# A change to a kernel

A Trainium2 kernel in Tile for eight cores. Each change is traced through the code before it is run; then its result is given, and at the end why.

## The inputs

From the reference program:

~~~python
D_MODEL = 1024
BATCH = 1
SEQ = 256
DEPTH = 2
HEAD_DIM = 64
D_MIX = D_MODEL
DN_HEADS = 6
DN_WIDTH = DN_HEADS * HEAD_DIM
FX_HEADS = 6
FX_WIDTH = FX_HEADS * HEAD_DIM
POOL_GROUPS = 4
POOL_WIDTH = D_MIX - DN_WIDTH - FX_WIDTH
POOL_GROUP_DIM = POOL_WIDTH // POOL_GROUPS
POOL_WINDOWS = (2, 4, 8, 16)
CONV_WIDTH = 4
DN_CHUNK = 64
FX_BLOCK = 128
D_FF = 2816
N_EXPERTS = 8
TOP_K = 2
D_FF_EXPERT = 1536
N_DENSE = (DEPTH + 1) // 2
N_MOE = DEPTH // 2
EPS = 1e-6
N_IN = 4 * DN_WIDTH + 2 * DN_HEADS + 3 * FX_WIDTH + FX_HEADS + POOL_WIDTH
kernel_name = 'hybrid_deltanet_fox_pool_moe'
F32 = jnp.float32
_drawn_inputs = setup_float32
def setup_float32(seed: int = 0) -> dict:
    key = jax.random.key(0)
    ks = list(jax.random.split(key, 32))
    counter = [0]
    def nk():
        counter[0] += 1
        return ks[counter[0] - 1]
    def nrm(shape, scale):
        return scale * jax.random.normal(nk(), shape, F32)
    def gain(shape):
        return 1.0 + nrm(shape, 0.05)
    L = DEPTH
    x = nrm((BATCH, SEQ, D_MODEL), 1.0)
    norm1 = gain((L, D_MODEL))
    w_in = nrm((L, D_MODEL, N_IN), D_MODEL ** -0.5)
    dn_conv = nrm((L, CONV_WIDTH, 3 * DN_WIDTH), CONV_WIDTH ** -0.5)
    dn_a_log = jnp.log(jax.random.uniform(nk(), (L, DN_HEADS), F32, 1.0, 16.0))
    dt0 = jnp.exp(jax.random.uniform(nk(), (L, DN_HEADS), F32, math.log(1e-3), math.log(1e-1)))
    dn_dt_bias = dt0 + jnp.log(-jnp.expm1(-dt0))
    dn_onorm = gain((L, HEAD_DIM))
    fx_qnorm = gain((L, HEAD_DIM))
    fx_knorm = gain((L, HEAD_DIM))
    fx_f_bias = 2.0 + nrm((L, FX_HEADS), 0.5)
    pool_w = nrm((L, POOL_GROUPS, POOL_GROUP_DIM, POOL_GROUP_DIM), POOL_GROUP_DIM ** -0.5)
    pool_scale = 1.0 + nrm((L, POOL_WIDTH), 0.1)
    w_out = nrm((L, D_MIX, D_MODEL), 0.5 * D_MIX ** -0.5)
    norm2 = gain((L, D_MODEL))
    ffn_gate = nrm((N_DENSE, D_MODEL, D_FF), D_MODEL ** -0.5)
    ffn_up = nrm((N_DENSE, D_MODEL, D_FF), D_MODEL ** -0.5)
    ffn_down = nrm((N_DENSE, D_FF, D_MODEL), 0.5 * D_FF ** -0.5)
    router = nrm((N_MOE, D_MODEL, N_EXPERTS), D_MODEL ** -0.5)
    moe_gate = nrm((N_MOE, N_EXPERTS, D_MODEL, D_FF_EXPERT), D_MODEL ** -0.5)
    moe_up = nrm((N_MOE, N_EXPERTS, D_MODEL, D_FF_EXPERT), D_MODEL ** -0.5)
    moe_down = nrm((N_MOE, N_EXPERTS, D_FF_EXPERT, D_MODEL), 0.5 * D_FF_EXPERT ** -0.5)
    return {'x': x, 'norm1': norm1, 'w_in': w_in, 'dn_conv': dn_conv, 'dn_a_log': dn_a_log,
            'dn_dt_bias': dn_dt_bias, 'dn_onorm': dn_onorm, 'fx_qnorm': fx_qnorm, 'fx_knorm': fx_knorm,
            'fx_f_bias': fx_f_bias, 'pool_w': pool_w, 'pool_scale': pool_scale, 'w_out': w_out,
            'norm2': norm2, 'ffn_gate': ffn_gate, 'ffn_up': ffn_up, 'ffn_down': ffn_down,
            'router': router, 'moe_gate': moe_gate, 'moe_up': moe_up, 'moe_down': moe_down}
def setup_float32(seed=0):
    import zlib
    import numpy as np
    out = dict(_drawn_inputs(seed))
    spreads = {}
    factors = {'fx_qnorm': 3.781, 'fx_knorm': 3.669}
    for name, (base, spread) in spreads.items():
        noise = np.random.default_rng([zlib.crc32(name.encode()), seed]).standard_normal(out[name].shape)
        drawn = base * np.exp(spread * noise) if base else spread * noise
        out[name] = __import__('jax').numpy.asarray(drawn.astype(out[name].dtype))
    for name, factor in factors.items():
        out[name] = (out[name] * factor).astype(out[name].dtype)
    return out
def setup_inputs():
    return {k: jnp.asarray(v).astype(jnp.bfloat16) for k, v in setup_float32(0).items()}
~~~

## The kernel

This version passes the check below. Parts that the changes do not touch are left out, as marked.

~~~python
import contextlib
import concourse.bass as bass
from concourse import mybir
F32 = mybir.dt.float32
BF = mybir.dt.bfloat16
I32 = mybir.dt.int32
AF = mybir.ActivationFunctionType
OP = mybir.AluOpType
AX = mybir.AxisListType
ET = mybir.EngineType
GROUPS = [list(range(8))]
AX8 = ("core_a", "core_b", "hbm")
EPS = 1e-6
NEG = -1.0e30
CLAMP = 40.0
LNEXP = "natural_log_exp_and_others"
def input_shard_spec():
    return {
        "w_out": (None, None, AX8),
        "ffn_gate": (None, None, AX8),
        "ffn_up": (None, None, AX8),
        "ffn_down": (None, AX8, None),
        "router": (None, AX8, None),
        "moe_gate": (None, AX8, None, None),
        "moe_up": (None, AX8, None, None),
        "moe_down": (None, AX8, None, None),
    }
def kernel(tc, ins, outs):
    nc = tc.nc
    with (
        tc.sbuf_pool(name="const", bufs=1) as cp,
        tc.sbuf_pool(name="work", bufs=1) as wp,
        tc.psum_pool(name="psum", bufs=2) as pp,
        nc.allow_low_precision("bf16 operands with fp32 accumulation"),
    ):
        with tc.manual_schedule(engines={ET.PE, ET.Activation, ET.DVE, ET.Pool}):
            _body(tc, nc, ins, outs[0], cp, wp, pp)
def _body(tc, nc, ins, out, cp, wp, pp):
    V, A, G, PE, SP = nc.vector, nc.scalar, nc.gpsimd, nc.tensor, nc.sync
    mm = PE.matmul
    def ct(shape, dt, name):
        return cp.tile(shape, dt, name=name)
    def wt(shape, dt, name, bufs=1):
        return wp.tile(shape, dt, name=name, tag=name, bufs=bufs)
    def ps(tag, shape, dt=F32):
        return pp.tile(shape, dt, name="ps_" + tag, tag=tag)
    TAGS = ("pj", "c0", "c1", "fx")
    def rng(v, lo, hi):
        return nc.s_assert_within(v, lo, hi, skip_runtime_bounds_check_because="function of the core index in range(8)")
    def off(eng):
        pid = eng.partition_id()
        is6 = rng(eng.snap((pid * 43) >> 8), 0, 1)
        is7 = rng(eng.snap((pid + 1) >> 3), 0, 1)
        h = rng(eng.snap(pid - is6 - is7), 0, 5)
        return pid, is6, is7, h
    def spin(n, rhs=None, tag="pj"):
        w = 512 if rhs is None else 256
        p = ps(tag, [128, 512])
        for i in range(n):
            mm(p[:, 0:w], lhsT=warm[:, 0:128], rhs=warm[:] if rhs is None else rhs,
               start=True, stop=True)
    warm = ct([128, 512], BF, "warm")
# ... lines 63 to 65 left out
    A.dma_start(out=stg0[:], in_=ins["norm1"][0].rearrange("(k p) -> k p", p=128))
    A.preload_act_table_set(LNEXP)
    xtok = cp.tile([128, 2, 1024], BF, name="xtok", tag="ag", bufs=3)
# ... lines 69 to 72 left out
    for l in range(2):
        W3.append(cp.tile([128, 8, 3, 128], BF, name=f"W3_{l}", tag=f"W3_{l}"))
# ... lines 75 to 77 left out
    def load_wab(l, e):
        e.dma_start(out=wab[:, l, :, 0:12], in_=wv[l][:, :, 1536:1548])
        e.dma_start(out=wab[:, l, :, 12:18], in_=wv[l][:, :, 2700:2706])
    load_wab(0, A)
    pb3 = ct([70, 3, 12], BF, "pb3")
    def load_pb3():
      for j, nm in enumerate(("dn_dt_bias", "dn_a_log", "fx_f_bias")):
        SP.dma_start(out=pb3[64:70, j, :], in_=ins[nm].rearrange("l h -> (l h)").unsqueeze(0).to_broadcast([6, 12]))
    pid, is6, is7, h = off(SP)
    def load_w3(l, b):
        if b == 0:
            o1 = h * 64 + is6 * (2706 - 320) + is7 * 128
            o2 = h * 64 + 1548 + is6 * (2770 - 1868) + is7 * 128
        else:
            o1 = h * 64 + 384 * b
            o2 = h * 64 + 1548 + 384 * b
        SP.dma_start(out=W3[l][:, :, b, 0:64], in_=wv[l][:, :, bass.ds(rng(SP.snap(o1), 0, 2898), 64)])
        SP.dma_start(out=W3[l][:, :, b, 64:128], in_=wv[l][:, :, bass.ds(rng(SP.snap(o2), 0, 2898), 64)])
    def load_w4(l):
        SP.dma_start(out=W4[l][:, :, 0:64], in_=wv[l][:, :, bass.ds(h * 64 + 1152, 64)])
# ... lines 98 to 120 left out
    def load_wo(l):
        wo = ins["w_out"][l]
        SP.dma_start(out=Wo[0:64, l, 0:6, :], in_=wo[0:384, :].rearrange("(k p) c -> p k c", p=64))
        SP.dma_start(out=Wo[64:128, l, 0:6, :], in_=wo[384:768, :].rearrange("(k p) c -> p k c", p=64))
        SP.dma_start(out=Wo[:, l, 6:8, :], in_=wo[768:1024, :].rearrange("(k p) c -> p k c", p=128))
# ... lines 126 to 144 left out
    def load_moe(k):
        SP.dma_start(out=Mg[:, k:k + 2, :], in_=mg[:, k:k + 2, :])
        SP.dma_start(out=Mu[:, k:k + 2, :], in_=mu[:, k:k + 2, :])
    load_moe(0)
    def load_moe_mid():
        V.memset(Mg[0:1, 2:6:2, 0:1], 0.0)
        V.memset(Mu[0:1, 2:6:2, 0:1], 0.0)
        load_moe(2)
        load_moe(4)
    def load_moe_rest():
        V.memset(Mg[0:1, 6, 0:1], 0.0)
        V.memset(Mu[0:1, 6, 0:1], 0.0)
        V.memset(Md[0:1, 0:12:4, 0:1], 0.0)
        load_moe(6)
        for k in range(0, 12, 4):
            SP.dma_start(out=Md[:, k:k + 4, :], in_=md[:, k:k + 4, :])
# ... lines 161 to 167 left out
    R = slice(64, 70)
    clampt = ct([128, 1], F32, "clampt")
# ... lines 170 to 172 left out
    G.affine_select(out=e6[R, :], in_=e6[R, :], pattern=[[-1, 6]], compare_op=OP.is_equal,
                    fill=0.0, base=0, channel_multiplier=1)
    keep = ct([70, 256], BF, "keep")
    G.memset(keep[R, :], 1.0)
    TLF = ct([128, 128], F32, "TLF")
    xrow = ct([128, 3, 256], F32, "xrow")
    bcol = ct([128, 1], F32, "bcol")
    G.memset(bcol[:], 0.0)
    for t in (TLF,):
        G.memset(t[:], 0.0)
        G.memset(t[R, :], 1.0)
    onesr = ct([128, 128], F32, "onesr")
    G.memset(onesr[:], 1.0 / (16 * 1024))
    tab = ct([128, 4, 8], F32, "tab")
    G.memset(tab[:], 0.0)
    G.memset(tab[:, 0, 0:6], 1.0)
    G.memset(tab[64:128, 1, :], 1.0)
# ... lines 190 to 203 left out
    ident = ct([128, 128], BF, "ident")
# ... lines 205 to 209 left out
    mF = ct([128, 128], BF, "mF")
# ... lines 211 to 216 left out
    def ecol(i):
        return e6[R, i:i + 1]
    rc_ = ct([70, 16], F32, "rc_")
    def rcol(i):
        return rc_[R, i:i + 1]
# ... lines 222 to 240 left out
    V.tensor_scalar(nhsel[:], hsel, -0.5, None, OP.mult)
    def rsqrt(o, i, scale=1.0, post=-0.5):
        A.activation(o, i, AF.Ln, bias=epst[0:o.shape[0], :], scale=scale)
        A.activation(o, o, AF.Exp, scale=post)
    xT0 = cp.tile([128, 8, 256], BF, name="xT0", tag="ag", bufs=3)
    gT = ct([128, 8], F32, "gT")
    pg0 = ps("pj", [128, 8], BF)
    PE.transpose(pg0[:], stg0[:], ident[0:8, 0:8])
    V.tensor_copy(gT[:], pg0[:])
    junk = cp.tile([128, 8, 128], BF, name="junk", tag="agh", bufs=4)
# ... lines 251 to 266 left out
    def w4_cols(l):
        for j, (c0, s0) in enumerate(((hv, 0), (hv + 6, 1), (hv + 12, 2))):
            V.tensor_copy(W4[l][:, :, 64 + s0:70:3], wab[:, l, :, bass.ds(c0, 1)].to_broadcast([128, 8, 2]))
# ... lines 270 to 274 left out
    pr0 = ps("fx", [128, 256])
# ... lines 276 to 279 left out
    def first_r():
        return r0
# ... lines 282 to 295 left out
    def rscales():
        for l in range(2):
            V.tensor_scalar(rcol(13 + l), ea[R, l:l + 1], ecol(0), None, OP.mult)
            V.tensor_scalar(rcol(11 + l), rcol(13 + l), -1.0, None, OP.mult)
            V.tensor_scalar(rcol(6 + l), ea[R, l:l + 1], ecol(3), -1.0, OP.mult, OP.mult)
            V.tensor_tensor(rcol(6 + l), rcol(6 + l), fb[R, :], OP.add)
# ... lines 302 to 314 left out
    def conv_cols():
        p = ps("c1", [64, 24], BF)
        PE.transpose(p[:], stgA[:], ident[0:24, 0:24])
        V.tensor_copy(sA_[:], p[:])
    def conv_diags(l):
        for b in (1, 0, 2):
            r = b * 8 + l * 4
            G.tensor_tensor(cdiag[:, r:r + 4, :], ident[0:64, 0:64].unsqueeze(1).to_broadcast([64, 4, 64]),
                            sA_[:, r:r + 4].unsqueeze(2).to_broadcast([64, 4, 64]), OP.mult)
    sT = ct([128, 12], F32, "sT")
    pls_ = ct([128, 2], F32, "pls_")
# ... lines 326 to 329 left out
    def pool_consts():
        G.memset(icnt[:], 1.0)
        G.tensor_scalar(icnt[:], icnt[:], ic16[:, 15:16], None, OP.mult)
        G.tensor_copy(icnt[:, 0:16], ic16[:])
    def late_params():
        p = ps("c0", [128, 12], BF)
        PE.transpose(p[:], stag[0:12, :], ident[0:12, 0:12])
        V.tensor_copy(sT[:], p[:])
        V.tensor_scalar(sT[64:128, 0:2], sT[64:128, 0:2], 0.125, None, OP.mult)
        V.memset(sT[0:64, 0:2], 0.125)
        V.memset(sT[0:64, 2:4], 1.0)
        V.tensor_scalar(onq[:], sT[0:64, 4:6], hsel[0:64, :], None, OP.mult)
        V.tensor_scalar(pls_[:], sT[:, 6:8], psel[:], None, OP.mult)
    def residual():
        pr = ps("c0", [128, 256])
        for b in range(2):
            mm(pr[:, b * 128:(b + 1) * 128], lhsT=xtok[:, b, bass.ds(pidp * 128, 128)], rhs=ident[:],
               start=True, stop=True)
        A.copy(res0[:], pr[:])
# ... lines 349 to 352 left out
    def moe_consts():
        G.tensor_scalar(io1[:], io_i[:], 1.0, None, OP.add)
        G.tensor_scalar(tri[:], io_i[:], io_pf[:], None, OP.is_ge)
        G.memset(onesb[:], 1.0)
        G.tensor_copy(Wr[:], Wrb[:])
    def exchange(sends, name):
        with multi([d for d, *_ in sends]) as send:
            for d, src, kind, pat in sends:
                send(d, src, kind, pat)
# ... lines 362 to 365 left out
            def send(d, src, kind, pat):
                sem = sems.pop(0)
                inc = cc.remote_dma_broadcast_einops(d[:], src, remote_sem=sem, **{kind: pat})
                pend.append((sem, inc, d))
            def wait():
                for sem, inc, d in pend:
                    cc.wait_inc(sem, inc, acquire=[d[:]])
                pend.clear()
# ... lines 374 to 376 left out
    def agtile(name):
        return cp.tile([128, 8, 256], BF, name=name, tag="ag", bufs=3)
    def allgather(src, name):
        dst = agtile(name)
        exchange([(dst, src, "repeat", "R p f -> S p R f")], name)
        return dst
    def share_x(res, gcol, name):
        xs = wt([128, 256], BF, "xs")
        V.tensor_scalar(xs[:], res[:], gcol, None, OP.mult)
        sq = wt([128, 256], BF, "sqs")
        A.activation(sq[:], res[:], AF.Square)
        p = ps("fx", [16, 256])
        mm(p[:], lhsT=ones16[:], rhs=sq[:], start=True, stop=True)
        ssr = wt([16, 256], F32, "ssr")
        V.tensor_copy(ssr[:], p[:])
        spin(3)
        spin(8, xs[:])
        dst = agtile(name)
        ssa = wt([128, 256], F32, "ssa")
        exchange([(dst, xs[:], "repeat", "R p f -> S p R f"),
                  (ssa, ssr[:], "repeat", "R p f -> S (R p) f")], name)
        return dst, ssa
    def row_rms(ssa):
        p = ps("fx", [128, 256])
        mm(p[:], lhsT=onesr[:], rhs=ssa[:], start=True, stop=True)
        r = wt([128, 256], F32, "r")
        rsqrt(r[:], p[:])
        return r
    D = slice(0, 64)
    H = slice(64, 128)
    JB = ((0, 256, 0), (256, 128, 128))
    def mixer(l, xT, rfun):
        pad = wt([128, 3, 260], BF, "pad")
        G.memset(pad[:, :, 0:4], 0.0)
        if l:
            r = rfun()
        p4 = ps("pj", [70, 256])
        for k in range(8):
            mm(p4[:], lhsT=W4[l][:, k, :], rhs=xT[:, k, :], start=(k == 0), stop=(k == 7))
        if l == 0:
            conv_cols()
            conv_diags(0)
            r = rfun()
        t4 = wt([70, 256], F32, "t4")
        V.tensor_tensor(t4[:], p4[:], r[0:70, :], OP.mult)
        rx = wt([70, 256], F32, "rx")
        ra = wt([70, 256], F32, "ra")
        A.activation(ra[R, :], t4[R, :], AF.Abs, scale=rcol(2), bias=rcol(4 + l))
        A.activation(ra[R, :], ra[R, :], AF.Exp, scale=-1.0)
        A.activation(ra[R, :], ra[R, :], AF.Ln, bias=1.0)
        sz = wt([64, 256], F32, "sz")
        G.tensor_scalar(sz[:], t4[D, :], -CLAMP, None, OP.max)
        qk = wt([128, 2, 256], BF, "qk")
        vT = wt([128, 256], BF, "vT")
        val = wt([70, 256], F32, "val")
        XR, XL, XLb = (xrow[:, i, :] for i in range(3))
        pj = {}
        def proj(b, tag):
            pj[b] = ps(tag, [128, 256])
            for k in range(8):
                mm(pj[b][:], lhsT=W3[l][:, k, b, :], rhs=xT[:, k, :], start=(k == 0), stop=(k == 7))
        def scaled(b):
            V.tensor_tensor(pad[:, b, 4:260], pj[b][:], r[:], OP.mult)
        pc = {}
        sk = wt([64, 256], F32, "sk")
        cl = wt([64, 2, 256], F32, "cl")
        sg = wt([64, 2, 256], F32, "sg")
        def conv(b, tag):
            pc[b] = ps(tag, [64, 256])
            for tau in range(4):
                mm(pc[b][:], lhsT=cdiag[:, b * 8 + l * 4 + tau, :], rhs=pad[D, b, 1 + tau:257 + tau],
                   start=(tau == 0), stop=(tau == 3))
        def sig(t, i, src=None):
            A.activation(t, t if src is None else src, AF.Ln if i == 1 else AF.Exp, **(
                dict(bias=1.0) if i == 1 else dict(scale=-1.0)))
        def clamped(t, b):
            V.tensor_scalar(t, pc[b][:], -CLAMP, None, OP.max)
        proj(1, "pj")
        scaled(1)
        G.tensor_copy(qk[H, 1, :], pad[H, 1, 4:260])
        V.tensor_scalar(rx[R, :], t4[R, :], rcol(2), rcol(4 + l), OP.mult, OP.add)
        proj(0, "c0")
        conv(1, "fx")
        scaled(0)
        G.tensor_copy(qk[H, 0, :], pad[H, 0, 4:260])
# ... lines 462 to 466 left out
        for i in range(3):
            sig(sk[:], i)
        V.scalar_tensor_tensor(rx[R, :], rx[R, :], 0.0, ra[R, :], OP.max, OP.add)
        V.tensor_tensor_scan(val[R, :], keep[R, :], rx[R, :], 0.0, OP.mult, OP.add)
        proj(2, "c1")
        conv(0, "fx")
        A.activation(XR[R, :], val[R, :], AF.Identity, scale=rcol(6 + l), bias=rcol(8))
        V.tensor_scalar(XLb[R, :], val[R, :], rcol(11 + l), rcol(15), OP.mult, OP.add)
        sqk = wt([128, 2, 256], BF, "sqk")
        V.tensor_tensor(qk[D, 1, :], sk[:], pc[1][:], OP.mult)
        V.tensor_tensor(sqk[:, 1, :], qk[:, 1, :], qk[:, 1, :], OP.mult)
        scaled(2)
        V.tensor_scalar(XL[R, :], val[R, :], rcol(11 + l), rcol(9), OP.mult, OP.add)
        clamped(cl[:, 0, :], 0)
        if l == 0:
            pool_consts()
            late_params()
        Z = 16
        xp = wt([128, Z + 256], F32, "xp")
        G.memset(xp[:, 0:Z], 0.0)
        G.tensor_copy(xp[:, Z:], pad[:, 0, 4:260])
        sA = wt([128, Z + 256], F32, "sA")
        tA = wt([128, Z + 256], F32, "tA")
        G.memset(sA[:, 0:1], 0.0)
        G.tensor_tensor(sA[:, 1:], xp[:, 1:], xp[:, 0:Z + 255], OP.add)
        for w, c in ((2, 1), (4, 2), (8, 3)):
            G.tensor_scalar(tA[:, w:], sA[:, 0:Z + 256 - w], sel[:, c:c + 1], None, OP.mult)
            G.tensor_tensor(sA[:, w:], sA[:, w:], tA[:, w:], OP.add)
        G.tensor_tensor(sA[:, Z:], sA[:, Z:], icnt[:], OP.mult)
        yp = wt([128, 256], BF, "yp")
        G.tensor_tensor(yp[:], sA[:, Z:], xp[:, Z:], OP.subtract)
        def expo_mat(x_, lhs, js=(0, 1)):
            for j in js:
                c0, n, i0 = JB[j]
                mm(x_[:, c0:c0 + n], lhsT=lhs[:, 128 * j:128 * j + 128], rhs=XR[:, i0:i0 + n], start=True, stop=False)
                mm(x_[:, c0:c0 + 128], lhsT=ident[:], rhs=mP[:], start=False, stop=True)
        EA = wt([128, 512], BF, "EA")
        EP = wt([128, 384], BF, "EP")
        rn = wt([128, 2, 256], F32, "rn")
        qn = wt([128, 2, 256], BF, "qn")
        spin(2, tag="c0")
        XA = ps("c0", [128, 512])
        expo_mat(XA, XLb, (0,))
        pn1 = ps("pj", [128, 256])
        mm(pn1[:], lhsT=bd[:], rhs=sqk[:, 1, :], start=True, stop=True)
        expo_mat(XA, XLb, (1,))
        conv(2, "fx")
        clamped(cl[:, 1, :], 2)
        XP = ps("fx", [128, 512])
        expo_mat(XP, XL)
        rsqrt(rn[:, 1, :], pn1[:])
        A.activation(EA[:, 0:384], XA[:, 0:384], AF.Exp)
        V.scalar_tensor_tensor(qn[:, 1, :], qk[:, 1, :], sT[:, 2 + l:3 + l], rn[:, 1, :], OP.mult, OP.mult)
        KK = ps("pj", [128, 512])
        for j, (c0, n, i0) in enumerate(JB):
            mm(KK[:, c0:c0 + n], lhsT=qn[D, 1, 128 * j:128 * j + 128], rhs=qn[D, 1, i0:i0 + n], start=True, stop=True)
        for i in range(3):
            sig(sg[:], i, cl[:] if i == 0 else None)
        def diag(t):
            return t.rearrange("p (a b) -> p a b", a=2)[:, :, 0:128]
        def lm(i):
            return lmask[:, i, :].unsqueeze(1).to_broadcast([128, 2, 128])
        Sl = wt([128, 3, 2, 128], BF, "Sl")
        EA0 = wt([128, 2, 128], BF, "EA0")
        V.tensor_tensor(EA0[:], diag(EA[:]), lm(0), OP.mult)
        V.tensor_tensor(Sl[:, 0], diag(KK[:]), EA0[:], OP.mult)
        S = wt([128, 2, 256], BF, "S")
        Sf = S[:].rearrange("p a b -> p (a b)")
        V.scalar_tensor_tensor(Sf[:, 0:384], KK[:, 0:384], -1.0, EA[:, 0:384], OP.mult, OP.mult)
        def masked(i):
            V.tensor_tensor(Sl[:, i], S[:, :, 0:128], lm(i), OP.mult)
        if l == 0:
# ... lines 539 to 541 left out
        PT = wt([128, 2, 256], BF, "PT")
        Vf = wt([128, 2, 64], BF, "Vf")
        Rv = wt([128, 2, 64], BF, "Rv")
        beta = wt([128, 2], F32, "beta")
        pe = wt([128, 2, 256], BF, "pe")
        nmx = wt([128, 2], F32, "nmx")
        rs = wt([128, 2], F32, "rs")
        rd = wt([128, 2, 128], BF, "rd")
        FT = wt([128, 3, 128], BF, "FT")
        plm = wt([128, 256], F32, "plm")
        snd = wt([128, 256], BF, "snd")
        gz = wt([64, 256], F32, "gz")
        L10 = wt([128, 128], BF, "L10")
        sc = [None, None]
        st = {}
        def scores(qb):
            n = 128 * (qb + 1)
            p = ps("fx", [128, 256])
            mm(p[:, 0:n], lhsT=TLF[:], rhs=XR[:, 0:n], start=True, stop=False)
            mm(p[:, n - 128:n], lhsT=ident[:], rhs=mF[:], start=False, stop=False)
            mm(p[:, 0:n], lhsT=qn[H, 0, 128 * qb:128 * qb + 128], rhs=qn[H, 1, 0:n], start=False, stop=True)
            sc[qb] = p
        def rowmax(qb):
            n = 128 * (qb + 1)
            V.tensor_reduce(nmx[:, qb:qb + 1], sc[qb][:, 0:n], AX.X, OP.max, negate=True)
        def expo(qb):
            n = 128 * (qb + 1)
            A.activation(pe[:, qb, 0:n], sc[qb][:, 0:n], AF.Exp, bias=nmx[:, qb:qb + 1], accum_out=rs[:, qb:qb + 1])
        def norm(qb):
            V.reciprocal(rs[:, qb:qb + 1], rs[:, qb:qb + 1])
            V.tensor_scalar(rd[:, qb, :], ident[:], rs[:, qb:qb + 1], None, OP.mult)
        def after_0():
            masked(2)
            pb = ps("fx", [128, 2])
            for j in range(2):
                mm(pb[:, j:j + 1], lhsT=XR[:, 128 * j:128 * j + 128], rhs=bcol[:], start=True, stop=True)
            st["pb"] = pb
        def after_a1():
            A.activation(beta[:], st["pb"][:], AF.Exp)
            sig(sz[:], 0)
            V.tensor_tensor(qk[D, 0, :], sg[:, 0, :], cl[:, 0, :], OP.mult)
            V.tensor_tensor(sqk[:, 0, :], qk[:, 0, :], qk[:, 0, :], OP.mult)
            G.tensor_tensor(vT[D], sg[:, 1, :], cl[:, 1, :], OP.mult)
            G.tensor_copy(vT[H], pad[H, 2, 4:260])
        def after_b1():
            pn0 = ps("pj", [128, 256])
            mm(pn0[:], lhsT=bd[:], rhs=sqk[:, 0, :], start=True, stop=True)
            A.activation(rn[:, 0, :], pn0[:], AF.Ln, bias=epst[:])
            p = ps("pj", [128, 128], BF)
            PE.transpose(p[:], S[:, 0, 128:256], ident[:])
            V.tensor_copy(L10[:], p[:])
        def after_c1():
            A.activation(rn[:, 0, :], rn[:, 0, :], AF.Exp, scale=-0.5)
            ptv = ps("pj", [128, 2, 128], BF)
            for j in range(2):
                PE.transpose(ptv[:, j, :], vT[:, 128 * j:128 * j + 128], ident[:])
            for j in range(2):
                V.tensor_scalar(Rv[:, j, :], ptv[:, j, 0:64], beta[:, j:j + 1], None, OP.mult)
            st["ptv"] = ptv
        def after_d1():
            V.scalar_tensor_tensor(qn[:, 0, :], qk[:, 0, :], sT[:, l:l + 1], rn[:, 0, :], OP.mult, OP.mult)
            A.activation(EP[:], XP[:, 0:384], AF.Exp)
            A.copy(Vf[:], st["ptv"][:, :, 64:128])
            QK = ps("pj", [128, 512])
            for j, (c0, n, i0) in enumerate(JB):
                mm(QK[:, c0:c0 + n], lhsT=qn[D, 1, 128 * j:128 * j + 128], rhs=qn[D, 0, i0:i0 + n],
                   start=True, stop=True)
            st["QK"] = QK
        def after_a2():
            scores(1)
            V.tensor_tensor(PT[:].rearrange("p a b -> p (a b)")[:, 0:384], st["QK"][:, 0:384], EP[:], OP.mult)
            sig(sz[:], 1)
        def after_b2():
            scores(0)
            rowmax(1)
            sig(sz[:], 2)
            G.tensor_tensor(gz[:], sz[:], t4[D, :], OP.mult)
            st["py"] = ps("pj", [128, 256])
            mm(st["py"][:], lhsT=pw[:, l, :], rhs=yp[:], start=True, stop=True)
        def after_c2():
            expo(1)
            rowmax(0)
        def after_d2():
            expo(0)
            norm(1)
        def stage(n, build, name, bufs=1):
            out_ = []
            for d in range(2):
                p = ps(f"c{d}", [128, n, 128])
                build(p, d)
                t = wt([128, n, 128], BF, f"{name}{d}", bufs)
                (V.tensor_copy if d == 0 else A.copy)(t[:], p[:])
                out_.append(t)
            return out_
        def acc(o, *terms):
            for i, (a_, b_) in enumerate(terms):
                mm(o, lhsT=a_, rhs=b_, start=(i == 0), stop=(i == len(terms) - 1))
        I_ = ident[:]
        masked(1)
        def b0(p, d):
            acc(p[:, 1, :], (I_, I_), (Sl[:, 0, d, :], I_))
            acc(p[:, 0, :], (I_, I_), (I_, Sl[:, 0, d, :]))
        T = stage(2, b0, "xy", 2)
        after_0()
        for g, hooks in ((1, (after_a1, after_b1, after_c1, after_d1)), (2, (after_a2, after_b2, after_c2, after_d2))):
            def ba(p, d):
                acc(p[:, 0, :], (Sl[:, g, d, :], T[d][:, 1, :]))
                acc(p[:, 1, :], (T[d][:, 1, :], Sl[:, g, d, :]))
            E1 = stage(2, ba, "e")
            hooks[0]()
            def bb(p, d):
                e, et = E1[d][:, 0, :], E1[d][:, 1, :]
                acc(p[:, 0, :], (et, e))
                acc(p[:, 1, :], (e, et))
                acc(p[:, 2, :], (I_, T[d][:, 0, :]), (e, T[d][:, 0, :]))
            E2 = stage(3, bb, "f")
            hooks[1]()
            def bc(p, d):
                e, et, ft = (E2[d][:, i, :] for i in range(3))
                acc(p[:, 0, :], (et, e))
                acc(p[:, 1, :], (I_, ft), (e, ft))
            E4 = stage(2, bc, "g")
            hooks[2]()
            def bd_(p, d):
                e, gt = E4[d][:, 0, :], E4[d][:, 1, :]
                acc(p[:, 0, :], (I_, gt), (e, gt))
                if g == 1:
                    acc(p[:, 1, :], (gt, I_), (gt, e))
            T = stage(2 if g == 1 else 1, bd_, "xy" if g == 1 else "xz", 2 if g == 1 else 1)
            hooks[3]()
        U = wt([128, 2, 64], BF, "U")
        pu = ps("c0", [128, 64])
        mm(pu[:], lhsT=T[0][:, 0, :], rhs=Rv[:, 0, :], start=True, stop=True)
        V.tensor_copy(U[:, 0, :], pu[:])
        pw_ = ps("c1", [128, 128])
        mm(pw_[:], lhsT=L10[:], rhs=T[1][:, 0, :], start=True, stop=True)
        WT = wt([128, 128], BF, "WT")
        A.copy(WT[:], pw_[:])
        pu = ps("c0", [128, 64])
        mm(pu[:], lhsT=T[1][:, 0, :], rhs=Rv[:, 1, :], start=True, stop=False)
        mm(pu[:], lhsT=WT[:], rhs=U[:, 0, :], start=False, stop=True)
        V.tensor_copy(U[:, 1, :], pu[:])
        A.activation(plm[:], st["py"][:], AF.Copy, scale=pls_[:, l:l + 1])
        pos_ = [ps("pj", [64, 128]) for _ in range(2)]
        mm(pos_[0][:], lhsT=U[:, 0, :], rhs=PT[:, 0, 0:128], start=True, stop=True)
        mm(pos_[1][:], lhsT=U[:, 0, :], rhs=PT[:, 0, 128:256], start=True, stop=False)
        norm(0)
        def fox():
            ppt = ps("fx", [128, 3, 128])
            for i, (qb, k0) in enumerate(((0, 0), (1, 0), (1, 128))):
                mm(ppt[:, i, :], lhsT=pe[:, qb, k0:k0 + 128], rhs=rd[:, qb, :], start=True, stop=True)
            A.copy(FT[:], ppt[:])
            pf = ps("fx", [128, 256])
            mm(pf[H, :], lhsT=Vf[:, 0, :], rhs=FT[:, 0:2, :].rearrange("p a b -> p (a b)"), start=True, stop=False)
            mm(pf[H, 128:256], lhsT=Vf[:, 1, :], rhs=FT[:, 2, :], start=False, stop=True)
            st["pf"] = pf
        osq = wt([64, 256], BF, "osq")
        og = wt([64, 256], F32, "sk")
        rno = wt([70, 256], F32, "ra")[0:64, :]
        A.activation(osq[:, 0:128], pos_[0][:], AF.Square)
        mm(pos_[1][:], lhsT=U[:, 1, :], rhs=PT[:, 1, 0:128], start=False, stop=True)
        pn2 = [ps(t, [64, 128]) for t in ("c0", "c1")]
        mm(pn2[0][:], lhsT=bd2[:], rhs=osq[:, 0:128], start=True, stop=True)
# ... lines 705 to 713 left out
                V.scalar_tensor_tensor(snd[H], st["pf"][H], hsel[H], plm[H], OP.mult, OP.add)
# ... lines 715 to 720 left out
    def wout(l, o, res, name):
        p = ps("c0", [128, 256])
        for k in range(8):
            mm(p[:], lhsT=Wo[:, l, k, :], rhs=o[:, k, :], start=(k == 0), stop=(k == 7))
        nres = ct([128, 256], F32, name)
        V.tensor_tensor(nres[:], p[:], res[:], OP.add)
        return nres
# ... lines 728 to 731 left out
    xT, ssa = share_x(res1, sT[:, 10:11], "xg1")
    moe_consts()
    hid = wt([128, 3, 256], BF, "hid")
    c0 = 0
    r = None
    for j, n in enumerate((128, 128, 96)):
        pg = ps("pj", [128, 256])
        pu = ps("c0", [128, 256])
        for k in range(8):
            mm(pg[0:n], lhsT=Wg[:, k, c0:c0 + n], rhs=xT[:, k, :], start=(k == 0), stop=(k == 7))
        if r is None:
            r = row_rms(ssa)
            A.preload_act_table_set("silu_and_others")
        for k in range(8):
# ... lines 746 to 758 left out
    parts = [cp.tile([128, 8, 128], BF, name=f"part{t}", tag="agh", bufs=4) for t in range(2)]
    rcs = [cp.tile([128, 8, 128], BF, name=f"rc0{t}", tag="agh", bufs=4) for t in range(2)]
    pds = {}
    def down(t, c0, js):
        if js[0] == 0:
            pds[t, c0] = ps({(0, 0): "c1", (0, 4): "fx", (1, 0): "pj", (1, 4): "c0"}[t, c0], [128, 4, 128])
        for j in js:
            n = (128, 128, 96)[j]
            for c in range(4):
                mm(pds[t, c0][:, c, :], lhsT=Wd[0:n, j, 128 * (c0 + c):128 * (c0 + c) + 128],
                   rhs=hid[0:n, j, 128 * t:128 * t + 128], start=(j == 0 and c == 0), stop=(j == 2 and c == 3))
    with multi(rcs) as send:
# ... lines 771 to 784 left out
        p = ps(("c0", "c1")[t], [128, 128])
# ... lines 786 to 788 left out
    xT, ssa = share_x(res2, sT[:, 9:10], "xg2")
# ... lines 790 to 792 left out
    CAP = 96
# ... lines 794 to 800 left out
    pls = ps("pj", [128, 2, 9])
# ... lines 802 to 807 left out
    x6 = cp.tile([128, 8, 2, 128], BF, name="x6", tag="ag", bufs=3)
    with multi([l6, x6]) as send:
        send(l6, lgs[:].rearrange("p a b -> p (a b)"), "repeat", "R p f -> S p R f")
        ptx = ps("c1", [128, 2, 128], BF)
# ... lines 812 to 831 left out
    pcs = ps("fx", [128, 3])
# ... lines 833 to 847 left out
    late = cp.tile([128, 8, 3, 128], BF, name="late", tag="W3_0")
# ... lines 849 to 851 left out
    def token_major():
        prt = ps("fx", [128, 2, 128])
        for b in range(2):
            mm(prt[:, b, :], lhsT=res3[:, 128 * b:128 * b + 128], rhs=identf[:], start=True, stop=True)
        A.copy(resT[:], prt[:].rearrange("p a b -> p (a b)"))
    def gates():
        V.tensor_tensor(d3[:, :, 0:1], mine[:], m8[:, :, 0:1], OP.subtract)
        V.tensor_tensor(d3[:, :, 1:2], m8[:, :, 1:2], m8[:, :, 0:1], OP.subtract)
        for b in range(2):
            A.activation(d3[:, b, :], d3[:, b, :], AF.Exp, scale=rcl[:, b:b + 1])
        V.tensor_scalar(den[:], d3[:, :, 1:2], 1.0, None, OP.add)
        V.reciprocal(den[:], den[:])
        V.tensor_tensor(gate[:].unsqueeze(2), d3[:, :, 0:1], den[:], OP.mult)
        V.tensor_tensor(gate[:], gate[:], inm[:], OP.mult)
    def expert(base):
# ... lines 867 to 871 left out
        for b in range(2):
            V.tensor_scalar(Pm[:, b, :], io1[:, 0:CAP], po_[:, b:b + 1], mr[:, b:b + 1], OP.is_equal, OP.mult)
        xgs = wt([128, 8, CAP], BF, "xgs")
        for q in range(2):
            p = ps(("pj", "c0")[q], [128, 4, CAP])
            for k in range(4):
                for b in range(2):
                    mm(p[:, k, :], lhsT=x6[:, 4 * q + k, b, :], rhs=Pm[:, b, :], start=(b == 0), stop=(b == 1))
            (A.copy if q else V.tensor_copy)(xgs[:, 4 * q:4 * q + 4, :], p[:])
        if not base:
            gates()
# ... lines 883 to 886 left out
        PgT = wt([CAP, 2, 128], BF, "PgT")
        hm = latef[:, 0:12 * CAP].rearrange("p (a b) -> p a b", a=12)
        ym = latef[:, 1536:2560]
        for j in range(0, 12, 2):
            pg = ps("pj", [128, 2, CAP])
            pu = ps("c0", [128, 2, CAP])
            for w_, p in ((Mg, pg), (Mu, pu)):
                for i in range(2):
                    for k in range(8):
# ... lines 896 to 901 left out
                ppg = ps("fx", [CAP, 2, 128], BF)
# ... lines 903 to 909 left out
        for q in range(2):
            p = ps(("c1", "fx")[q], [CAP, 512])
# ... lines 912 to 916 left out
            else:
                V.tensor_copy(ym[0:CAP, 0:512], p[:])
        for b in range(2):
            pq = []
            for q in range(2):
                p = ps(("pj", "c0")[q], [128, 4, 128])
                mm(p[:].rearrange("p a b -> p (a b)"), lhsT=PgT[:, b, :], rhs=ym[0:CAP, 512 * q:512 * q + 512],
                   start=True, stop=True)
                pq.append(p)
            yield pq
    pms = [cp.tile([128, 8, 128], BF, name=f"pm{b}", tag="agh", bufs=4) for b in range(2)]
    rcs = [cp.tile([128, 8, 128], BF, name=f"rc1{b}", tag="agh", bufs=4) for b in range(2)]
    fin = ct([128, 2, 128], BF, "fin")
    fo_t = cp.tile([128, 8, 3, 128], BF, name="fo_t", tag="W3_1")
# ... lines 931 to 945 left out
            p = ps(("c1", "fx")[b], [128, 128])
# ... lines 947 to 953 left out
~~~

## The check

Each version is built for the chip and then run in the instruction-level simulator with its race detector on. The run must end, and the outputs must be finite and agree with the reference within bounds. A version can fail by a data race, a semaphore race, a deadlock, NaN or inf, wrong values, a read of memory that it has not written, or a refusal by the build. The simulator fills memory that was never written with NaN and refuses most reads of bytes that still belong to an earlier tile. Tile gives a tile its slot at its first write; tiles of one tag take their slots in the order in which the code first writes them, while other ready work may be reordered; a deadlock over slots is found when the kernel is built.

## Change 1, to the kernel above

~~~diff
--- before.py
+++ after.py
@@ -43,8 +43,7 @@
     def wt(shape, dt, name, bufs=1):
         return wp.tile(shape, dt, name=name, tag=name, bufs=bufs)
     def ps(tag, shape, dt=F32):
-        return pp.tile(shape, dt, name="ps_" + tag, tag=tag)
-    TAGS = ("pj", "c0", "c1", "fx")
+        return pp.tile(shape, dt, name="ps_" + tag, tag=tag, bufs=1 if tag in ("c0", "c1") else 2)
     def rng(v, lo, hi):
         return nc.s_assert_within(v, lo, hi, skip_runtime_bounds_check_because="function of the core index in range(8)")
     def off(eng):
@@ -183,6 +182,8 @@
         G.memset(t[R, :], 1.0)
     onesr = ct([128, 128], F32, "onesr")
     G.memset(onesr[:], 1.0 / (16 * 1024))
+    onesh = ct([128, 128], BF, "onesh")
+    G.memset(onesh[:], 1.0 / (16 * 1024))
     tab = ct([128, 4, 8], F32, "tab")
     G.memset(tab[:], 0.0)
     G.memset(tab[:, 0, 0:6], 1.0)
@@ -387,18 +388,18 @@
         A.activation(sq[:], res[:], AF.Square)
         p = ps("fx", [16, 256])
         mm(p[:], lhsT=ones16[:], rhs=sq[:], start=True, stop=True)
-        ssr = wt([16, 256], F32, "ssr")
+        ssr = wt([16, 256], BF, "ssr")
         V.tensor_copy(ssr[:], p[:])
         spin(3)
         spin(8, xs[:])
         dst = agtile(name)
-        ssa = wt([128, 256], F32, "ssa")
+        ssa = wt([128, 256], BF, "ssa")
         exchange([(dst, xs[:], "repeat", "R p f -> S p R f"),
                   (ssa, ssr[:], "repeat", "R p f -> S (R p) f")], name)
         return dst, ssa
     def row_rms(ssa):
         p = ps("fx", [128, 256])
-        mm(p[:], lhsT=onesr[:], rhs=ssa[:], start=True, stop=True)
+        mm(p[:], lhsT=onesh[:], rhs=ssa[:], start=True, stop=True)
         r = wt([128, 256], F32, "r")
         rsqrt(r[:], p[:])
         return r
@@ -408,10 +409,10 @@
     def mixer(l, xT, rfun):
         pad = wt([128, 3, 260], BF, "pad")
         G.memset(pad[:, :, 0:4], 0.0)
-        if l:
-            r = rfun()
         p4 = ps("pj", [70, 256])
         for k in range(8):
+            if l and k == 4:
+                r = rfun()
             mm(p4[:], lhsT=W4[l][:, k, :], rhs=xT[:, k, :], start=(k == 0), stop=(k == 7))
         if l == 0:
             conv_cols()
@@ -426,6 +427,7 @@
         A.activation(ra[R, :], ra[R, :], AF.Ln, bias=1.0)
         sz = wt([64, 256], F32, "sz")
         G.tensor_scalar(sz[:], t4[D, :], -CLAMP, None, OP.max)
+        gz = wt([64, 256], F32, "gz")
         qk = wt([128, 2, 256], BF, "qk")
         vT = wt([128, 256], BF, "vT")
         val = wt([70, 256], F32, "val")
@@ -439,8 +441,9 @@
             V.tensor_tensor(pad[:, b, 4:260], pj[b][:], r[:], OP.mult)
         pc = {}
         sk = wt([64, 256], F32, "sk")
-        cl = wt([64, 2, 256], F32, "cl")
-        sg = wt([64, 2, 256], F32, "sg")
+        vc = wt([64, 256], F32, "vc")
+        sv = wt([64, 256], F32, "sv")
+        sq = wt([64, 256], F32, "sq")
         def conv(b, tag):
             pc[b] = ps(tag, [64, 256])
             for tau in range(4):
@@ -451,6 +454,8 @@
                 dict(bias=1.0) if i == 1 else dict(scale=-1.0)))
         def clamped(t, b):
             V.tensor_scalar(t, pc[b][:], -CLAMP, None, OP.max)
+        for i in range(3):
+            sig(sz[:], i)
         proj(1, "pj")
         scaled(1)
         G.tensor_copy(qk[H, 1, :], pad[H, 1, 4:260])
@@ -469,15 +474,17 @@
         V.scalar_tensor_tensor(rx[R, :], rx[R, :], 0.0, ra[R, :], OP.max, OP.add)
         V.tensor_tensor_scan(val[R, :], keep[R, :], rx[R, :], 0.0, OP.mult, OP.add)
         proj(2, "c1")
-        conv(0, "fx")
+        conv(0, "sx")
         A.activation(XR[R, :], val[R, :], AF.Identity, scale=rcol(6 + l), bias=rcol(8))
         V.tensor_scalar(XLb[R, :], val[R, :], rcol(11 + l), rcol(15), OP.mult, OP.add)
         sqk = wt([128, 2, 256], BF, "sqk")
         V.tensor_tensor(qk[D, 1, :], sk[:], pc[1][:], OP.mult)
+        scaled(2)
         V.tensor_tensor(sqk[:, 1, :], qk[:, 1, :], qk[:, 1, :], OP.mult)
-        scaled(2)
         V.tensor_scalar(XL[R, :], val[R, :], rcol(11 + l), rcol(9), OP.mult, OP.add)
-        clamped(cl[:, 0, :], 0)
+        A.activation(sq[:], pc[0][:], AF.Relu, bias=clampt[D, :])
+        A.activation(sq[:], sq[:], AF.Exp, scale=-1.0, bias=clampt[D, :])
+        sig(sq[:], 1)
         if l == 0:
             pool_consts()
             late_params()
@@ -489,6 +496,8 @@
         tA = wt([128, Z + 256], F32, "tA")
         G.memset(sA[:, 0:1], 0.0)
         G.tensor_tensor(sA[:, 1:], xp[:, 1:], xp[:, 0:Z + 255], OP.add)
+        G.tensor_copy(vT[H], pad[H, 2, 4:260])
+        G.tensor_tensor(gz[:], sz[:], t4[D, :], OP.mult)
         for w, c in ((2, 1), (4, 2), (8, 3)):
             G.tensor_scalar(tA[:, w:], sA[:, 0:Z + 256 - w], sel[:, c:c + 1], None, OP.mult)
             G.tensor_tensor(sA[:, w:], sA[:, w:], tA[:, w:], OP.add)
@@ -511,17 +520,17 @@
         mm(pn1[:], lhsT=bd[:], rhs=sqk[:, 1, :], start=True, stop=True)
         expo_mat(XA, XLb, (1,))
         conv(2, "fx")
-        clamped(cl[:, 1, :], 2)
+        clamped(vc[:], 2)
         XP = ps("fx", [128, 512])
-        expo_mat(XP, XL)
+        expo_mat(XP, XL, (0,))
         rsqrt(rn[:, 1, :], pn1[:])
         A.activation(EA[:, 0:384], XA[:, 0:384], AF.Exp)
         V.scalar_tensor_tensor(qn[:, 1, :], qk[:, 1, :], sT[:, 2 + l:3 + l], rn[:, 1, :], OP.mult, OP.mult)
         KK = ps("pj", [128, 512])
         for j, (c0, n, i0) in enumerate(JB):
             mm(KK[:, c0:c0 + n], lhsT=qn[D, 1, 128 * j:128 * j + 128], rhs=qn[D, 1, i0:i0 + n], start=True, stop=True)
-        for i in range(3):
-            sig(sg[:], i, cl[:] if i == 0 else None)
+        sig(sq[:], 2)
+        sig(sv[:], 0, vc[:])
         def diag(t):
             return t.rearrange("p (a b) -> p a b", a=2)[:, :, 0:128]
         def lm(i):
@@ -550,17 +559,17 @@
         FT = wt([128, 3, 128], BF, "FT")
         plm = wt([128, 256], F32, "plm")
         snd = wt([128, 256], BF, "snd")
-        gz = wt([64, 256], F32, "gz")
         L10 = wt([128, 128], BF, "L10")
         sc = [None, None]
         st = {}
-        def scores(qb):
+        def scores(qb, early):
             n = 128 * (qb + 1)
-            p = ps("fx", [128, 256])
-            mm(p[:, 0:n], lhsT=TLF[:], rhs=XR[:, 0:n], start=True, stop=False)
-            mm(p[:, n - 128:n], lhsT=ident[:], rhs=mF[:], start=False, stop=False)
-            mm(p[:, 0:n], lhsT=qn[H, 0, 128 * qb:128 * qb + 128], rhs=qn[H, 1, 0:n], start=False, stop=True)
-            sc[qb] = p
+            if early:
+                sc[qb] = ps("sx", [128, 256])
+                mm(sc[qb][:, 0:n], lhsT=TLF[:], rhs=XR[:, 0:n], start=True, stop=False)
+                mm(sc[qb][:, n - 128:n], lhsT=ident[:], rhs=mF[:], start=False, stop=False)
+            else:
+                mm(sc[qb][:, 0:n], lhsT=qn[H, 0, 128 * qb:128 * qb + 128], rhs=qn[H, 1, 0:n], start=False, stop=True)
         def rowmax(qb):
             n = 128 * (qb + 1)
             V.tensor_reduce(nmx[:, qb:qb + 1], sc[qb][:, 0:n], AX.X, OP.max, negate=True)
@@ -571,59 +580,60 @@
             V.reciprocal(rs[:, qb:qb + 1], rs[:, qb:qb + 1])
             V.tensor_scalar(rd[:, qb, :], ident[:], rs[:, qb:qb + 1], None, OP.mult)
         def after_0():
-            masked(2)
+            V.tensor_tensor(qk[D, 0, :], sq[:], pc[0][:], OP.mult)
+            V.tensor_tensor(sqk[:, 0, :], qk[:, 0, :], qk[:, 0, :], OP.mult)
+            sig(sv[:], 1)
             pb = ps("fx", [128, 2])
             for j in range(2):
                 mm(pb[:, j:j + 1], lhsT=XR[:, 128 * j:128 * j + 128], rhs=bcol[:], start=True, stop=True)
             st["pb"] = pb
         def after_a1():
-            A.activation(beta[:], st["pb"][:], AF.Exp)
-            sig(sz[:], 0)
-            V.tensor_tensor(qk[D, 0, :], sg[:, 0, :], cl[:, 0, :], OP.mult)
-            V.tensor_tensor(sqk[:, 0, :], qk[:, 0, :], qk[:, 0, :], OP.mult)
-            G.tensor_tensor(vT[D], sg[:, 1, :], cl[:, 1, :], OP.mult)
-            G.tensor_copy(vT[H], pad[H, 2, 4:260])
-        def after_b1():
             pn0 = ps("pj", [128, 256])
             mm(pn0[:], lhsT=bd[:], rhs=sqk[:, 0, :], start=True, stop=True)
+            sig(sv[:], 2)
+            A.activation(beta[:], st["pb"][:], AF.Exp)
             A.activation(rn[:, 0, :], pn0[:], AF.Ln, bias=epst[:])
+            masked(2)
+        def after_b1():
+            V.tensor_tensor(vT[D], sv[:], vc[:], OP.mult)
+            expo_mat(XP, XL, (1,))
+            A.activation(rn[:, 0, :], rn[:, 0, :], AF.Exp, scale=-0.5)
             p = ps("pj", [128, 128], BF)
             PE.transpose(p[:], S[:, 0, 128:256], ident[:])
             V.tensor_copy(L10[:], p[:])
         def after_c1():
-            A.activation(rn[:, 0, :], rn[:, 0, :], AF.Exp, scale=-0.5)
+            V.scalar_tensor_tensor(qn[:, 0, :], qk[:, 0, :], sT[:, l:l + 1], rn[:, 0, :], OP.mult, OP.mult)
+            A.activation(EP[:], XP[:, 0:384], AF.Exp)
             ptv = ps("pj", [128, 2, 128], BF)
             for j in range(2):
                 PE.transpose(ptv[:, j, :], vT[:, 128 * j:128 * j + 128], ident[:])
+            st["ptv"] = ptv
+            scores(0, True)
+        def after_d1():
+            scores(1, False)
             for j in range(2):
-                V.tensor_scalar(Rv[:, j, :], ptv[:, j, 0:64], beta[:, j:j + 1], None, OP.mult)
-            st["ptv"] = ptv
-        def after_d1():
-            V.scalar_tensor_tensor(qn[:, 0, :], qk[:, 0, :], sT[:, l:l + 1], rn[:, 0, :], OP.mult, OP.mult)
-            A.activation(EP[:], XP[:, 0:384], AF.Exp)
+                V.tensor_scalar(Rv[:, j, :], st["ptv"][:, j, 0:64], beta[:, j:j + 1], None, OP.mult)
             A.copy(Vf[:], st["ptv"][:, :, 64:128])
+        def after_a2():
+            scores(0, False)
+            rowmax(1)
             QK = ps("pj", [128, 512])
             for j, (c0, n, i0) in enumerate(JB):
                 mm(QK[:, c0:c0 + n], lhsT=qn[D, 1, 128 * j:128 * j + 128], rhs=qn[D, 0, i0:i0 + n],
                    start=True, stop=True)
             st["QK"] = QK
-        def after_a2():
-            scores(1)
-            V.tensor_tensor(PT[:].rearrange("p a b -> p (a b)")[:, 0:384], st["QK"][:, 0:384], EP[:], OP.mult)
-            sig(sz[:], 1)
         def after_b2():
-            scores(0)
-            rowmax(1)
-            sig(sz[:], 2)
-            G.tensor_tensor(gz[:], sz[:], t4[D, :], OP.mult)
+            expo(1)
+            rowmax(0)
             st["py"] = ps("pj", [128, 256])
             mm(st["py"][:], lhsT=pw[:, l, :], rhs=yp[:], start=True, stop=True)
         def after_c2():
-            expo(1)
-            rowmax(0)
-        def after_d2():
             expo(0)
             norm(1)
+            V.tensor_tensor(PT[:].rearrange("p a b -> p (a b)")[:, 0:384], st["QK"][:, 0:384], EP[:], OP.mult)
+        def after_d2():
+            norm(0)
+            A.activation(plm[:], st["py"][:], AF.Copy, scale=pls_[:, l:l + 1])
         def stage(n, build, name, bufs=1):
             out_ = []
             for d in range(2):
@@ -632,12 +642,15 @@
                 t = wt([128, n, 128], BF, f"{name}{d}", bufs)
                 (V.tensor_copy if d == 0 else A.copy)(t[:], p[:])
                 out_.append(t)
+            for _ in range(2):
+                mm(XP[:, 384:512], lhsT=warm[:, 0:128], rhs=warm[:, 0:128], start=True, stop=True)
             return out_
         def acc(o, *terms):
             for i, (a_, b_) in enumerate(terms):
                 mm(o, lhsT=a_, rhs=b_, start=(i == 0), stop=(i == len(terms) - 1))
         I_ = ident[:]
         masked(1)
+        scores(1, True)
         def b0(p, d):
             acc(p[:, 1, :], (I_, I_), (Sl[:, 0, d, :], I_))
             acc(p[:, 0, :], (I_, I_), (I_, Sl[:, 0, d, :]))
@@ -669,6 +682,16 @@
                     acc(p[:, 1, :], (gt, I_), (gt, e))
             T = stage(2 if g == 1 else 1, bd_, "xy" if g == 1 else "xz", 2 if g == 1 else 1)
             hooks[3]()
+        def fox0():
+            ppt = ps("fx", [128, 3, 128])
+            for i, (qb, k0) in enumerate(((0, 0), (1, 0), (1, 128))):
+                mm(ppt[:, i, :], lhsT=pe[:, qb, k0:k0 + 128], rhs=rd[:, qb, :], start=True, stop=True)
+            A.copy(FT[:], ppt[:])
+        def fox():
+            pf = ps("fx", [128, 256])
+            mm(pf[H, :], lhsT=Vf[:, 0, :], rhs=FT[:, 0:2, :].rearrange("p a b -> p (a b)"), start=True, stop=False)
+            mm(pf[H, 128:256], lhsT=Vf[:, 1, :], rhs=FT[:, 2, :], start=False, stop=True)
+            st["pf"] = pf
         U = wt([128, 2, 64], BF, "U")
         pu = ps("c0", [128, 64])
         mm(pu[:], lhsT=T[0][:, 0, :], rhs=Rv[:, 0, :], start=True, stop=True)
@@ -681,20 +704,10 @@
         mm(pu[:], lhsT=T[1][:, 0, :], rhs=Rv[:, 1, :], start=True, stop=False)
         mm(pu[:], lhsT=WT[:], rhs=U[:, 0, :], start=False, stop=True)
         V.tensor_copy(U[:, 1, :], pu[:])
-        A.activation(plm[:], st["py"][:], AF.Copy, scale=pls_[:, l:l + 1])
+        fox0()
         pos_ = [ps("pj", [64, 128]) for _ in range(2)]
         mm(pos_[0][:], lhsT=U[:, 0, :], rhs=PT[:, 0, 0:128], start=True, stop=True)
         mm(pos_[1][:], lhsT=U[:, 0, :], rhs=PT[:, 0, 128:256], start=True, stop=False)
-        norm(0)
-        def fox():
-            ppt = ps("fx", [128, 3, 128])
-            for i, (qb, k0) in enumerate(((0, 0), (1, 0), (1, 128))):
-                mm(ppt[:, i, :], lhsT=pe[:, qb, k0:k0 + 128], rhs=rd[:, qb, :], start=True, stop=True)
-            A.copy(FT[:], ppt[:])
-            pf = ps("fx", [128, 256])
-            mm(pf[H, :], lhsT=Vf[:, 0, :], rhs=FT[:, 0:2, :].rearrange("p a b -> p (a b)"), start=True, stop=False)
-            mm(pf[H, 128:256], lhsT=Vf[:, 1, :], rhs=FT[:, 2, :], start=False, stop=True)
-            st["pf"] = pf
         osq = wt([64, 256], BF, "osq")
         og = wt([64, 256], F32, "sk")
         rno = wt([70, 256], F32, "ra")[0:64, :]
@@ -736,7 +749,7 @@
     r = None
     for j, n in enumerate((128, 128, 96)):
         pg = ps("pj", [128, 256])
-        pu = ps("c0", [128, 256])
+        pu = ps("sx", [128, 256])
         for k in range(8):
             mm(pg[0:n], lhsT=Wg[:, k, c0:c0 + n], rhs=xT[:, k, :], start=(k == 0), stop=(k == 7))
         if r is None:
@@ -761,7 +774,7 @@
     pds = {}
     def down(t, c0, js):
         if js[0] == 0:
-            pds[t, c0] = ps({(0, 0): "c1", (0, 4): "fx", (1, 0): "pj", (1, 4): "c0"}[t, c0], [128, 4, 128])
+            pds[t, c0] = ps({(0, 0): "c1", (0, 4): "fx", (1, 0): "pj", (1, 4): "sx"}[t, c0], [128, 4, 128])
         for j in js:
             n = (128, 128, 96)[j]
             for c in range(4):
@@ -873,7 +886,7 @@
             V.tensor_scalar(Pm[:, b, :], io1[:, 0:CAP], po_[:, b:b + 1], mr[:, b:b + 1], OP.is_equal, OP.mult)
         xgs = wt([128, 8, CAP], BF, "xgs")
         for q in range(2):
-            p = ps(("pj", "c0")[q], [128, 4, CAP])
+            p = ps(("pj", "sx")[q], [128, 4, CAP])
             for k in range(4):
                 for b in range(2):
                     mm(p[:, k, :], lhsT=x6[:, 4 * q + k, b, :], rhs=Pm[:, b, :], start=(b == 0), stop=(b == 1))
@@ -889,7 +902,7 @@
         ym = latef[:, 1536:2560]
         for j in range(0, 12, 2):
             pg = ps("pj", [128, 2, CAP])
-            pu = ps("c0", [128, 2, CAP])
+            pu = ps("sx", [128, 2, CAP])
             for w_, p in ((Mg, pg), (Mu, pu)):
                 for i in range(2):
                     for k in range(8):
@@ -919,7 +932,7 @@
         for b in range(2):
             pq = []
             for q in range(2):
-                p = ps(("pj", "c0")[q], [128, 4, 128])
+                p = ps(("pj", "sx")[q], [128, 4, 128])
                 mm(p[:].rearrange("p a b -> p (a b)"), lhsT=PgT[:, b, :], rhs=ym[0:CAP, 512 * q:512 * q + 512],
                    start=True, stop=True)
                 pq.append(p)
~~~

### Trace

1. Hunks in order.
 - `ps`: bufs 1 for c0 and c1, otherwise 2; `TAGS` removed; a new tag "sx" appears lower down.
 - `onesh`: [128,128] bf16 constant, Pool memset.
 - `share_x`/`row_rms`: `ssr`, `ssa` become bf16; the matmul uses `onesh`.
 - `mixer` head: `rfun()` for l=1 moves into the `p4` loop at k == 4.
 - `gz` is allocated earlier; `cl`, `sg` become `vc`, `sv`, `sq`; the three sigmoid steps on `sz` move up.
 - `conv(0)` goes to sx; `scaled(2)` swaps with a square; `sq` is built by Relu/Exp/Ln.
 - Pool: the `vT[H]` copy and `gz` move up.
 - `XP`: j=0 early, j=1 in `after_b1`; filler matmuls into `XP[:, 384:512]` in `stage`.
 - `scores` splits into early and late halves; hooks are reordered; `norm(0)`, `plm` and `fox0` move up.
 - FFN and expert: c0 uses become sx.

2. Bank total. The tags give pj 2, c0 1, c1 1, fx 2, sx 2, which is 8. PSUM has eight 2 KiB banks per partition by the Trainium skill's PSUM page. The largest tile, [128,512] F32, is exactly 2048 bytes. The pool fits with none left over. SBUF: `cl` and `sg` gave 4 KiB, `vc`, `sv`, `sq` take 3 KiB, `onesh` adds 256 B and `ssr`/`ssa` shrink, so it falls.

3. Can c0 with one slot deadlock? The four engines run in code order, so a cycle needs a tile first written before the previous tile's last access in code order. The c0 sequence from layer 0's mixer to `wout` is:
 - `proj(0)`, read by `scaled(0)`;
 - `late_params`, read by `V.tensor_copy(sT...)`;
 - `spin(2, tag="c0")`, with no reader;
 - `XA`, read by the `EA` Exp;
 - `stage` d=0 tiles, each copied before the next;
 - `pu`, copied to `U[:, 0, :]`; the second `pu`, copied to `U[:, 1, :]`; `pn2[0]`; then `wout`.
 Each reader precedes the next first write.

4. c1: `conv_cols` is copied at once; `proj(2)` is read by `scaled(2)`; stage d=1 tiles are copied by `A.copy`; `pw_` is copied to `WT`; `pn2[1]` follows. Later `down(0,0)` holds c1 until its evacuation, which lies in omitted lines, before the `("c0", "c1")[t]` tile. Printed c1 lives never overlap.

5. sx, layer 0. `pc[0]` takes one slot at `conv(0, "sx")`. `scores(1, True)` takes the other while `pc[0]` still lives, since `after_0` reads it in `V.tensor_tensor(qk[D, 0, :], sq[:], pc[0][:], OP.mult)`. `scores(0, True)` comes third in the first `after_c1`, two hooks after that read. `sc[1]` ends at `expo(1)` and `sc[0]` at `expo(0)`, both before layer 1's `conv(0)`. Two lives at most.

6. fx: `pc[1]`, `pc[2]`, `XP`, `pb`, `ppt`, `pf`. `XP` needs `pc[1]` freed: its reader `qk[D, 1, :]` is earlier. The filler matmuls keep `XP` alive to the last `stage`. Beside it only `pb` is written, after `clamped(vc[:], 2)` has read `pc[2]`; `pb` ends at `beta`. `ppt` in `fox0` and `pf` follow the last filler. No third life.

7. pj: `pn0`, the `L10` transpose, `ptv`, `QK`, `py`, two `pos_`. `ptv` lives from `after_c1` to `after_d1`; `QK` from `after_a2` to `after_c2`; `py` from `after_b2` to `after_d2`. `QK` and `py` fill both slots, and both are read before `pos_[0]` is written.

8. Does the filler with `start=True` ruin `XP`? The PSUM page states that first_mm clears bits of the bank, not data. The j=0 group (0:256) ends before any filler; j=1 issues its two matmuls back to back in `after_b1`; no other filler falls inside. Columns 384:512 are never read, and `EP` reads 0:384. A filler following the ACT read shares the bank, but it is the same tile, so Tile's bank-level dependency serializes the two engines. No collision follows.

9. Is the `sc[1]` partial sum safe across the gap? Its bank belongs to `sc[1]` alone; only a first_mm or a bf16 PE transpose into that bank clears bits, and none occurs before `scores(1, False)` in `after_d1`. The bits cover columns 0:256, so the late matmul adds. `sc[0]` behaves alike: early in g=1 `after_c1`, late in `after_a2`, over 0:128. `rowmax(1)` follows the late half, as `rowmax(0)` does its own.

10. `row_rms` inside `p4`: after k=3 a matmul goes to an fx bank, then k=4..7 continue in the pj bank. Different banks keep separate bits. `r` is written before `t4` uses it.

11. Do the bf16 operands mix dtypes? `onesh` and `ssa` are both bf16, and 1/16384 is a power of two, hence exact. `ssr` rounds each core's sum by at most about 2^-9, averaged over eight; the rsqrt halves it. This is bf16-scale error. `ssa` reaches dense `row_rms` and presumably the second mixer; `onesr` remains for other use in omitted lines. The remote pair `ssr`/`ssa` changes together, so each transfer is [16,256] bf16 into 16 rows.

12. Sigmoid chain for q. If `clampt` holds 40 (its fill is omitted), Relu(x+40) = max(x,-40)+40, then Exp(-y+40) = exp(-max(x,-40)), then Ln(1+.), then Exp(-.), the sigmoid. At x=-40 the value is about 2e17, finite. Multiplying raw `pc[0]` instead of the clamped value changes only x<-40, where the product is negligible. The ScalarE page lists relu as filler in every set. The fill rests on unseen lines.

13. The v and z chains: `sv` takes step 0 from `vc`, step 1 in `after_0`, step 2 in `after_a1`, then `vT[D]` in `after_b1`, before the transpose in `after_c1`. `vT[H]` is copied after `scaled(2)` writes `pad[:, 2]`. `sz` passes all three steps before `gz` multiplies by `t4`. Pool operands are all SBUF, so Pool stays off PSUM; `vT[D]` moved to DVE with both inputs at partition 0.

14. Q chain order: `sqk[:, 0]` in `after_0`, `pn0` and Ln in `after_a1`, Exp in `after_b1`, `qn[:, 0]` in `after_c1`, then the score in `after_d1` and `QK` in `after_a2`. `EP` needs j=1 of `XP`, written one hook earlier. `PT` in `after_c2` follows both. `Sl[:, 2]` from `masked(2)` in `after_a1` precedes g=2. `Rv` in g=1 `after_d1` uses `beta` from `after_a1`. `norm(0)` in `after_d2` follows `expo(0)`, so `fox0` reads complete `rd` and `pe`.

15. FFN and expert: `pu`, `down(1,4)`, gathers and `pq` move from a two-slot c0 to a two-slot sx with identical counts; `pq` over two b values takes two slots each of pj and sx. Omitted users (expert, multi are partly left out) are not judged. `TAGS` has no printed user; an omitted one would be a build-time name error.

16. Forecast: no fault is found in printed lines. The riskiest new access is the filler into the `XP` bank around its split groups; the line closing it is `expo_mat(XP, XL, (1,))` issuing its pair with nothing between, with `EP` limited to 0:384. The remaining risk is an omitted c0/c1 or `TAGS` user. A pass is expected.

Verdict before the run: it passes the check (chance of passing: 80 in 100).

### Result

The version passed the check.

## Why change 1 passed

A near version deadlocked:

~~~text
concourse.bass_interp.DeadlockException: Deadlock detected!
Tile ps_pj_680 (needed by I-681, InstMatmult from kernel.py::629) is waiting for a slot of tag 'pj' of pool 'psum' (bufs=2); all of that tag's slots are held by ps_pj_510, ps_pj_659.
If the tiles on a line above must be live at the same time, raise bufs= for their tag or give some of them another tag.
Core 0, ins I-683, InstMatmult from kernel.py::650 deadlocked waiting for instruction I-681, InstMatmult from kernel.py::629 to start in instruction I-683
Core 0, ins I-684, InstMatmult from kernel.py::650 deadlocked waiting for instruction I-683, InstMatmult from kernel.py::650 to start in instruction I-684
[cut]
~~~

From that version to this one:

~~~diff
--- before.py
+++ after.py
@@ -644,5 +644,5 @@
                 out_.append(t)
             for _ in range(2):
-                mm(KK[:, 384:512], lhsT=warm[:, 0:128], rhs=warm[:, 0:128], start=True, stop=True)
+                mm(XP[:, 384:512], lhsT=warm[:, 0:128], rhs=warm[:, 0:128], start=True, stop=True)
             return out_
         def acc(o, *terms):
~~~

The place that could most easily break is the filler in `stage`, because it keeps one PSUM tile alive to the last `stage`. Code rule: a tile holds its slot until its last access, and `pj`, `fx`, `sx` have two slots.

Here the filler writes `mm(XP[:, 384:512], ...)`. `XP` holds one `fx` slot; beside it only `pb` needs the other, and `beta` frees that. The scores went to "sx", and `ppt` and `pf` come after the last filler. So `fx` never needs a third slot.

The near version wrote `mm(KK[:, 384:512], ...)`, holding a `pj` slot instead. Later `QK`, written in `after_a2` and read by `PT` in `after_c2`, takes the second, and `st["py"]` in `after_b2` needs a third. The message says `ps_pj_680`, needed by I-681, waits while `ps_pj_510` and `ps_pj_659` hold the slots. The last hunk starts at line 644, so line 629 is the matmul into `st["py"]` and line 650 the one in `acc`. `QK` is written on PE before `py`, so the waiting tile is `py` and the holders are `KK` and `QK`. The fillers that end `KK`'s life stand behind `py`'s matmul on PE. `PT` stands behind the next stage's DVE copy, which waits for I-683 and I-684, the `acc` matmuls behind I-681. Neither slot can free.

In this version `KK` ends at the `Sf` product, so `QK` and `py` fill `pj` exactly. The deadlock arises in the build, so no program reaches a chip.

The trace in hindsight. Step 6 decides it: `XP` lives through every filler and only `pb` joins it. Step 7 supplies the other half, `QK` and `py` filling `pj`, though its list leaves out `p4`, `pj[1]`, `pn1` and `KK`, which come before the hooks.

Step 1, "c0 uses become sx": not all; the FFN tile `ps(("c0", "c1")[t], [128, 128])` keeps its tags. Step 3's list leaves out the c0 tile of `residual`, whose call is not printed, and the reader of `pn2[0]` is not printed either. Step 5, "two hooks after that read": three; the read is in `after_0`, then `after_a1`, `after_b1`, `after_c1`. Step 11, "at most about 2^-9": bf16 has seven stored fraction bits, so the bound is 2^-8, and about 2^-9 only after the rsqrt.

Step 11's "presumably the second mixer" and its "other use" of `onesr`, step 12's `clampt` value, and steps 4, 15 and 16 on c1, `TAGS` and other users rested on left-out lines. The pass settles that none breaks the simulator check; it does not print the `clampt` value. Step 16 ranks the split groups above the slot life that the near version broke.

To carry over. When filler matmuls write an existing PSUM tile inside a loop, extend that tile's life to the last filler and recount its tag's live tiles at every hook, including pairs such as `QK` and `py` that already fill the tag.
